# A change to a kernel

A Trainium2 kernel in raw Bass. Each change is traced through the code before it is run; then its result is given, and at the end why.

## The inputs

From the reference program:

~~~python
D_MODEL = 1024
BATCH = 1
SEQ = 512
DEPTH = 2
DEC_BATCH = 8
DEC_SEQ = 1
PAST_LEN = 512
PAGE_SIZE = 128
N_MIXERS = 2
N_HEADS = 16
HEAD_DIM = D_MODEL // N_HEADS
D_FF = 2816
CONV_WIDTH = 31
D_PLE = 256
Q_BLOCK = 128
RMS_EPS = 1e-6
LN_EPS = 1e-5
LOGIT_BIAS_INIT = -7.0
N_ATTN_LAYERS = (DEPTH + 1) // 2
N_CONV_LAYERS = DEPTH // 2
kernel_name = "stickbreaking_conformer_macaron_step"
~~~

The reference program's inputs, by name, type and shape:

~~~text
x_prompt: float32 [1, 512, 1024]
x_sample: float32 [8, 1, 1024]
cache_k: float32 [1, 40, 128, 16, 64]
cache_v: float32 [1, 40, 128, 16, 64]
state_conv: float32 [1, 8, 30, 1024]
page_table: int32 [8, 4]
p_prompt: float32 [2, 1, 512, 256]
p_sample: float32 [2, 8, 1, 256]
norm_ffn1: float32 [2, 1024]
ffn1_wg: float32 [2, 1024, 2816]
ffn1_wu: float32 [2, 1024, 2816]
ffn1_wd: float32 [2, 2816, 1024]
norm_mix: float32 [2, 1024]
attn_w_qkv: float32 [1, 1024, 3072]
attn_q_norm: float32 [1, 64]
attn_k_norm: float32 [1, 64]
attn_logit_bias: float32 [1, 16]
attn_w_o: float32 [1, 1024, 1024]
conv_w_in: float32 [1, 1024, 2048]
conv_w_dw: float32 [1, 31, 1024]
conv_b_dw: float32 [1, 1024]
conv_ln_g: float32 [1, 1024]
conv_ln_b: float32 [1, 1024]
conv_w_out: float32 [1, 1024, 1024]
norm_ffn2: float32 [2, 1024]
ffn2_wg: float32 [2, 1024, 2816]
ffn2_wu: float32 [2, 1024, 2816]
ffn2_wd: float32 [2, 2816, 1024]
norm_ple: float32 [2, 1024]
ple_w_gate: float32 [2, 1024, 1024]
ple_w_proj: float32 [2, 256, 1024]
~~~

## The kernel

This version passes the check below. Parts that the changes do not touch are left out, as marked.

~~~python
from contextlib import ExitStack
import concourse.bass as bass
from concourse import mybir
F32 = mybir.dt.float32
F32R = mybir.dt.float32r
BF16 = mybir.dt.bfloat16
I32 = mybir.dt.int32
ACT = mybir.ActivationFunctionType
ALU = mybir.AluOpType
AX = mybir.AxisListType
ds = bass.ds
P = 128
D = 1024
KD = D // P
# ... lines 15 to 19 left out
NS = 8
# ... lines 21 to 24 left out
NP = KD
PG = 4
UNITS = 5
TAPS = 31
PAD = TAPS - 1
# ... lines 30 to 42 left out
def build(nc, io):
    ctx = ExitStack()
    with ctx:
        def sb(name, shape, dt=F32):
            return ctx.enter_context(nc.sbuf_tensor(name, shape, dt))
        def sem(name):
            return ctx.enter_context(nc.semaphore(name))
# ... lines 50 to 90 left out
        (o_hi, o_lo, k_f, sg_p, sg_m, a_t, kc, vc, zs, runs, aw) = phase_memory(
            ("o_hi", [P, KD, T], F32R), ("o_lo", [P, KD, T], F32R), ("k_f", [P, T], F32),
            ("sg_p", [P, UNITS, TP], F32), ("sg_m", [P, 4, TP], F32), ("a_t", [P, 2, 4, 3, P], F32),
            ("kc", [P, PG, D], F32), ("vc", [P, PG, D], F32),
            ("zs", [P, 2, PG, NH], F32), ("runs", [P, PG, NH], F32), ("aw", [P, 2, PG, Q], F32))
        q_all, = phase_memory(("q_all", [P, KD, T], F32))
        conv_kept = (("g_last", [P, KD, PAD + NS], F32), ("y", [P, KD, T], F32), ("cv_tok", [PAD + NS, D], F32))
        g_last, y, cv_tok, mean_4, g_pad, g4, diag4, own_a, own_b, st_rows, st = phase_memory(
            *conv_kept, ("mean_4", [P, T], F32), ("g_pad", [P, 2, PAD + TP], F32), ("g4", [P, 2, 4, GW], F32), ("diag4", [P, KD, 4, GROUPS, Q], F32),
            ("own_a", [P, 2, TP], F32), ("own_b", [P, 2, TP], F32),
            ("st_rows", [4 * PAD, 2, D], F32), ("st", [P, KD, NS, PAD], F32))
# ... lines 102 to 111 left out
        q_bc = p_tok[:, :, :].rearrange("p n f -> p (n f)")
# ... lines 113 to 117 left out
        g_rows = nc.dram_tensor("g_rows", (2, P, PAD + TP), F32, kind="Internal").ap()
# ... lines 119 to 201 left out
        def load_slab(sp, n, j, src, kt):
            sp.wait_ge(slab_lo, n - 1)
            dst = w_raw[:, j, 0:kt * P].rearrange("p (k c) -> p k c", k=kt)
            sp.dma_start(dst, src).then_inc(slab_in[j], 16)
# ... lines 206 to 232 left out
        def x_post_dve(dve, at_, layer, which, m):
            dve.wait_ge(h_hi_ok, at_["xt"] + m + 1)
            dve.scalar_tensor_tensor(h_lo[:, ds(m, 1), :].rearrange("p a t -> p (a t)"),
                                     x[:, ds(m, 1), :].rearrange("p a t -> p (a t)"), gain_col(layer, which, m),
                                     h_hi[:, ds(m, 1), :].rearrange("p a t -> p (a t)").bitcast(F32),
                                     ALU.mult, ALU.subtract).then_inc(h_lo_ok, 1)
# ... lines 239 to 259 left out
        def scaled(dve, out, s, n):
            dve.wait_ge(slab_used, n + 1)
            dve.tensor_tensor(halves(out), slot(s), halves(rms[:, :]), ALU.mult).then_inc(evac, 1)
        def add_to_x(dve, s, n, m, factor):
            dve.wait_ge(slab_used, n + 1)
            xm = x[:, ds(m, 1), :].rearrange("p a (b n) -> p (a b) n", b=2)
            dve.scalar_tensor_tensor(xm, slot(s), factor, xm, ALU.mult, ALU.add).then_inc(evac, 1)
        def slab_src(w, m, k0=0, kt=KD):
            return w.rearrange("(k p) f -> p k f", p=P)[:, k0:k0 + kt, ds(m * P, P)]
        def up_sp(sp, a, layer, wg, wu):
            n0 = a["slab"]
            with sp.Fori(1 if n0 == 0 else 0, KF) as f:
                for j, w in ((0, wg), (1, wu)):
                    load_slab(sp, n0 + 2 * f + j, j, slab_src(w[layer], f), KD)
# ... lines 274 to 280 left out
        def hidden_dve(dve, a, f):
            dve.wait_ge(act_fn, a["fn"] + f + 1)
            dve.wait_ge(evac, a["tile"] + 2 * f + 2)
            dve.tensor_tensor(s_prod[:, :], s_act[:, :], s_up[:, :], ALU.mult).then_inc(prod_ok, 1)
# ... lines 285 to 288 left out
        def up_act(act, a, prev):
            n0 = a["slab"]
            for j in range(2) if prev else ():
                if n0:
                    split_hi(act, n0 + j, n0 // 2, j)
                elif j:
# ... lines 295 to 348 left out
        def to_x_sp(sp, a, spt, w, loaded=0):
            n0 = a["slab"]
            with sp.Fori(loaded // 2, KD * spt // 2) as step:
                m = 2 // spt * step
                for j in range(2):
                    src = slab_src(w, m, j * KH, KH) if spt == 2 else slab_src(w, m + j)
                    load_slab(sp, n0 + spt * m + j, j, src, KH if spt == 2 else KD)
# ... lines 356 to 419 left out
        def load_sp(sp):
# ... lines 421 to 430 left out
            for j, w in ((0, io["ffn1_wg"]), (1, io["ffn1_wu"])):
                sp.dma_start(w_raw[:, j, 0:KD * P].rearrange("p (k c) -> p k c", k=KD),
                             slab_src(w[0], 0)).then_inc(slab_in[j], 16)
# ... lines 434 to 495 left out
        def load_dve(dve):
# ... lines 497 to 511 left out
            dve.tensor_scalar(minus_bias[:, :], ps[:, 2, 1, 0:NH], -1.0, None, ALU.mult).then_inc(vec_ok, 1)
            dve.tensor_scalar(qk_gain[:, 0:1], qk_gain[:, 0:1], HD ** -0.5, None, ALU.mult).then_inc(vec_ok, 1)
# ... lines 514 to 558 left out
        k_cache_in = [sem(f"k_cache_in{g}") for g in range(PG)]
# ... lines 560 to 568 left out
        q_bc_in = sem("q_bc_in")
# ... lines 570 to 575 left out
        kq_ok = sem("kq_ok")
# ... lines 577 to 588 left out
        zw_ok = sem("zw_ok")
# ... lines 590 to 594 left out
        sv_ok = sem("sv_ok")
# ... lines 596 to 620 left out
        def attn_sp(sp):
            n0 = M["slab"]
            def kv(hp, c):
                load_slab(sp, n0 + NP + 2 * hp + c, c, qkv_src(1 + c, hp), KD)
            def page_of(cache, dst, done, b, g):
                page = sp.value_load(pages[0:1, b * PG + g:b * PG + g + 1], min_val=0, max_val=cache.shape[1] - 1)
                rows = cache[0].rearrange("n p h d -> n p (h d)")[ds(page, 1), :, :]
                sp.dma_start(dst[:, g, :], rows.rearrange("a p f -> p (a f)")).then_inc(done[g], 16)
            def k_page(b, g):
                page_of(io["cache_k"], kc, k_cache_in, b, g)
            def v_page(b, g):
                page_of(io["cache_v"], vc, v_cache_in, b, g)
            def q_spread(b):
                sp.dma_start(q_bc, q_rows[b:b + 1, :].broadcast_to([P, D])).then_inc(q_bc_in, 16)
            for m in range(NP):
                load_slab(sp, n0 + m, m % 2, qkv_src(0, m), KD)
            sp.wait_ge(first_in[3], 16)
            sp.wait_ge(slab_used, n0)
            for g in range(PG):
                k_page(0, g)
            for g in range(PG):
                v_page(0, g)
            for hp in range(2):
                for c in range(2):
                    kv(hp, c)
            for c in range(2):
                sp.wait_ge(qt_ok, c + 1)
                sp.dma_start(q_rows[:, c * TP:(c + 1) * TP], q_row[c]).then_inc(q_rows_in, 16)
            sp.wait_ge(q_rows_in, 32)
            q_spread(0)
            def next_keys(b):
                sp.wait_ge(kp_ok, kp_count(b - 1, PG - 1))
                if b > 1:
                    sp.wait_ge(kq_ok, PG * b - kp_count(b - 1, PG - 1))
                q_spread(b)
# ... lines 656 to 666 stand in the diff
                        v_page(hp - 1, g)
                if hp + 2 < NP:
                    kv(hp + 2, 1)
                elif hp + 2 == NP:
# ... lines 671 to 676 stand in the diff
                    for g in range(PG):
                        sp.wait_ge(zs_ok, 5 * (NS - 1) + g + 1)
                        page_of(io["cache_v"], kc, k_cache_in, NS - 1, g)
        def attn_pe(pe):
            n0, t0 = M["slab"], M["tile"]
            def part(n, j, s, kts, wait_k=None):
                return products(pe, slot(s), j, 0, kts, h_hi, h_lo, 0, kts[0] == 0, kts[-1] == KD - 1, wait_k)
            def whole(n, j, wait_k=None):
                pe.wait_ge(slab_lo, n + 1)
                pe.wait_ge(evac, t0 - n0 + n - 1)
                part(n, j, j, range(KD), wait_k).then_inc(slab_used, 1)
            def head_sums(m, c, s):
                pe.wait_ge(sq_qk, m + 1)
                for b in range(2):
                    ins = pe.matmul(ps[:, s, b, 0:HALF], head_ones[:, :], square[:, c, b * HALF:(b + 1) * HALF],
                                    start=True, stop=True)
                ins.then_inc(head_mm, 1)
            whole(n0, 0, lambda k: pe.wait_ge(h_lo_ok, M["xt"] - KD + k + 1))
            pe.wait_ge(evac, t0)
            stat_pe(pe, M)
            whole(n0 + 1, 1)
            head_sums(0, 0, 2)
            whole(n0 + 2, 0)
            pe.wait_ge(rms_ok, M["norm"] + 1)
            head_sums(1, 1, 3)
            whole(n0 + 3, 1)
            pe.wait_ge(head_log, 1)
            head_sums(2, 0, 2)
            with pe.Fori(2, NP // 2) as half:
                for j in range(2):
                    m = 2 * half + j
# ... lines 708 to 722 left out
            def k_turned(hp):
                if hp:
                    pe.wait_ge(zw_ok, 4 * hp)
# ... lines 726 to 732 left out
            def bank_free(hp, use):
# ... lines 734 to 741 left out
                elif use_ < OS:
                    pe.wait_ge(at_ok, UNITS * hp_ + use_ - TURNED + 1)
                elif use_ == OS:
# ... lines 745 to 800 left out
            def sample_values(b):
                pe.wait_ge(aw_ok, b + 1)
                pe.wait_ge(sv_ok, 2 * b)
                v = vc if b < NS - 1 else kc
                for g in range(PG):
                    if b < NS - 1:
                        pe.wait_ge(v_cache_in[g], 16 * b + 16)
                    else:
                        pe.wait_ge(k_cache_in[g], 16 * NS + 16)
                for c in range(2):
                    for g in range(PG):
                        ins = pe.matmul(sv_banks(b)[c][g * Q:(g + 1) * Q, :], aw[:, b % 2, g, :], v[:, g, c * TP:(c + 1) * TP],
                                        start=True, stop=True)
                ins.then_inc(sv_mm, 1)
            def sample_output(b):
                pe.wait_ge(sv_ok, 2 * b + 2)
# ... lines 817 to 824 left out
            def sample_sums(b):
                pe.wait_ge(zw_ok, 4 * b + 3)
                if b + 1 < NP:
                    pe.wait_ge(head_log, NP + b + 2)
                pe.matmul(cs_ps, from_here[:, :], sps[:, :, :].rearrange("p g c -> p (g c)"), start=True, stop=False)
                pe.matmul(cs_ps[:, 0:(PG - 1) * NH], ones[:, :],
                          runs[:, 0:PG - 1, :].rearrange("p g c -> p (g c)"), start=False, stop=True).then_inc(cs_mm, 1)
            def chunk(hp, c):
                s = c // 4
                n = n0 + NP + 2 * hp + 2 + s
                if c % 4 == 0:
                    pe.wait_ge(slab_lo, n + 1)
                    pe.wait_ge(evac, t0 + NP + 2 * hp + 1 + s)
                    if s:
                        pe.wait_ge(vt_ok, 2 * hp + 2)
                        if hp >= 2:
                            pe.wait_ge(sv_ok, 2 * hp - 2)
                    else:
                        pe.wait_ge(kt_ok, 2 * hp + 2)
                        if hp:
                            pe.wait_ge(zw_ok, 4 * hp)
# ... lines 846 to 851 left out
                        pe.wait_ge(o_lo_ok, hp)
                    products(pe, slot(s), s, 0, range(c % 4 * 2, min(c % 4 * 2 + 2, KD - 1)), o_hi, o_lo, 0,
                             c % 4 == 0, False, None, (0,))
            whole(n0 + NP, 0)
            pe.wait_ge(head_log, NP - 2)
            head_sums(NP - 1, 1, 3)
            whole(n0 + NP + 1, 1)
            k_sums(0)
            q_turned()
            k_turned(0)
            pe.wait_ge(const_ok, 10)
            for hp in range(NP - 1):
                scores(hp, (0, 1))
                scores(hp, (2, 3))
                v_turned(hp)
                scores_last(hp)
                chunk(hp, 0)
                chunk(hp, 1)
                if hp >= 2:
                    pe.wait_ge(vt_ok, 2 * hp + 2)
                    sample_values(hp - 2)
                chunk(hp, 2)
                chunk(hp, 3)
                turned(hp, 0)
                turned(hp, 1)
                turned(hp, 2)
                turned(hp, 3)
                chunk(hp, 4)
                k_sums(hp + 1)
                turned(hp, 4)
                chunk(hp, 5)
                if hp >= 2:
                    sample_output(hp - 2)
                output_a(hp)
                sample_sums(hp)
                chunk(hp, 6)
                output_b(hp)
                k_turned(hp + 1)
                chunk(hp, 7)
            hp = NP - 1
            scores(hp, (0, 1))
            scores(hp, (2, 3))
            v_turned(hp)
            scores_last(hp)
            chunk(hp, 0)
            chunk(hp, 1)
            pe.wait_ge(vt_ok, 2 * hp + 2)
            sample_values(hp - 2)
            chunk(hp, 2)
# ... lines 901 to 918 stand in the diff
            chunk(hp, 7)
            sample_output(hp)
        def attn_out_pe(pe):
            n0, t0 = at["mixout", 0]["slab"], at["mixout", 0]["tile"]
            pe.wait_ge(o_lo_ok, NP)
            for m in range(2):
                products(pe, slot(m), m, 0, range(KD - 1, KD), o_hi, o_lo, 0, False, True, None, (0,))
            pe.wait_ge(os_lo_ok, NS)
            for m in range(2):
                products(pe, slot(m), m, 0, range(KD), o_hi, o_lo, 0, True, True, None, (1,)).then_inc(slab_used, 1)
            with pe.Fori(1, KD // 2) as half:
                for j in range(2):
                    m = 2 * half + j
                    pe.wait_ge(slab_lo, n0 + m + 1)
                    pe.wait_ge(evac, t0 + m - 1)
                    products(pe, slot(j), j, 0, range(KD), o_hi, o_lo, 0, True, True).then_inc(slab_used, 1)
        def attn_act(act, prev):
            n0, t0 = M["slab"], M["tile"]
            def squares(m, src, c, t):
                act.wait_ge(evac, t + 1)
                act.activation(square[:, c, :], src[:, :], ACT.Square).then_inc(sq_qk, 1)
            def factor(m, s, dst):
                if not isinstance(m, int) or m:
                    act.wait_ge(head_r, m)
                act.wait_ge(head_mm, m + 1)
                act.activation(halves(log_ms[:, :]), slot(s), ACT.Ln, scale=1.0 / HD, bias=eps[:, 0:1]).then_inc(head_log, 1)
                act.wait_ge(head_log, m + 1)
                act.activation(dst[:, :], log_ms[:, :], ACT.Exp, scale=-0.5).then_inc(head_r, 1)
            def q_step(m, half, j):
                split_hi(act, n0 + m, n0 // 2 + half, j)
                squares(m - 2, q_at(j), j, t0 + m - 2)
# ... lines 950 to 1026 left out
            def sample_exp(b):
                act.wait_ge(zw_ok, 4 * b + 4)
# ... lines 1029 to 1032 left out
            def sample_softplus(b):
                act.wait_ge(zs_ok, 5 * b + 5)
                if b:
                    act.wait_ge(zw_ok, 4 * b - 3)
# ... lines 1037 to 1050 left out
            def next_v(hp):
                split_hi(act, n0 + NP + 2 * hp + 3, (n0 + NP) // 2 + hp + 1, 1)
# ... lines 1053 to 1056 left out
            for hp in range(NP - 1):
# ... lines 1058 to 1063 left out
                next_v(hp)
# ... lines 1065 to 1088 left out
            next_v(hp)
# ... lines 1090 to 1102 left out
        def attn_dve(dve, prev_evac, prev_lo):
            n0, t0 = M["slab"], M["tile"]
            def normed(m, dst, src, factor, c):
                dve.wait_ge(head_r, m + 1)
                dve.scalar_tensor_tensor(dst, src[:, :], qk_gain[:, c:c + 1], factor[:, :],
                                         ALU.mult, ALU.mult).then_inc(qk_ok, 1)
# ... lines 1109 to 1111 left out
            def q_step(m, j):
                if not isinstance(m, int) or m > 4:
                    dve.wait_ge(qk_ok, m - 3)
                elif m == 4:
# ... lines 1116 to 1123 left out
                prev_lo(j)
            dve.wait_ge(rms_ok, M["norm"] + 1)
            for m in range(2, 6):
                q_step(m, m % 2)
            with dve.Fori(3, NP // 2 + 1) as half:
                for j in range(2):
                    q_step(2 * half + j, j)
            q_normed(NP - 1, 1)
            def k_evac(hp):
                dve.wait_ge(qk_ok, NP + hp)
                scaled(dve, k_raw[:, :], 0, n0 + NP + 2 * hp)
            def v_evac(hp):
                if hp:
                    dve.wait_ge(vt_mm, hp)
                scaled(dve, v_f[:, :], 1, n0 + NP + 2 * hp + 1)
            def ready(hp):
                dve.wait_ge(evac, t0 + NP + 2 * hp + 1)
                if hp:
                    dve.wait_ge(z_mm, UNITS * hp)
                    dve.wait_ge(kt_mm, hp)
                normed(NP + hp, k_f[:, :], k_raw, qk_r, 1)
            def later_product(hp, u):
                n = UNITS * hp + u
                dve.wait_ge(sm_ok, n + 1)
                for hd, i, c in UNIT[u]:
                    m = sg_m[:, n % 4, c:c + (i + 1) * P][:, ::-1]
                    ins = dve.tensor_tensor_scan(m, m, zero[:, :].broadcast_to([P, (i + 1) * P]), 1.0, ALU.mult, ALU.max)
                ins.then_inc(scan_ok, 1)
            def weights(hp, u):
                n = UNITS * hp + u
                dve.wait_ge(scan_ok, n + 1)
# ... lines 1155 to 1167 stand in the diff
                    dve.wait_ge(zw_ok, 4 * b - 4)
                dve.tensor_reduce(zs[:, b % 2, g, :], kc[:, g, :].rearrange("p (h d) -> p h d", d=HD),
                                  AX.X, ALU.add).then_inc(zs_ok, 1)
            def page_bias(b):
                z = zs[:, b % 2, :, :]
                dve.wait_ge(zs_ok, 5 * b + 4)
                dve.tensor_tensor(z, z, bias[:, :].unsqueeze(1).broadcast_to([P, PG, NH]), ALU.add).then_inc(zs_ok, 1)
            def page_sums(b):
                dve.wait_ge(ls_ok, 3 * b + 3)
                if b:
                    dve.wait_ge(cs_mm, b)
                dve.scalar_tensor_tensor(sps[:, :, :], zs[:, b % 2, :, :], 0.0, ls[:, :, :],
                                         ALU.max, ALU.add).then_inc(zw_ok, 1)
                dve.wait_ge(zw_ok, 4 * b + 1)
                dve.tensor_tensor(runs[:, 1, :], sps[:, 2, :], sps[:, 3, :], ALU.add).then_inc(zw_ok, 1)
                dve.tensor_copy(runs[:, 2, :], sps[:, 3, :])
                dve.wait_ge(zw_ok, 4 * b + 2)
                dve.tensor_tensor(runs[:, 0, :], runs[:, 1, :], sps[:, 1, :], ALU.add).then_inc(zw_ok, 1)
            def page_weights(b):
                z = zs[:, b % 2, :, :].rearrange("p g c -> p (g c)")
                dve.wait_ge(cs_mm, b + 1)
                dve.tensor_tensor(z, z, cs_ps, ALU.subtract).then_inc(zw_ok, 1)
            def sample_own(b):
                dve.wait_ge(sv_mm, b + 1)
                if b:
                    dve.wait_ge(os_mm, b)
                for c in range(2):
                    dve.tensor_tensor(own_heads[c].rearrange("p j (h d) -> p j h d", d=HD),
                                      sv_banks(b)[c].rearrange("p (j h d) -> p j h d", j=2, d=HD),
                                      head_at[:, c * KD:(c + 1) * KD].rearrange("p (j h) -> p j h", j=2).unsqueeze(
                                          3).broadcast_to([P, 2, 4, HD]),
                                      ALU.mult).then_inc(sv_ok, 1)
            def sample_lo(b):
                dve.wait_ge(os_hi_ok, b + 1)
                dve.tensor_tensor(sample_at(o_lo, b), os_at(b), sample_at(o_hi, b).bitcast(F32),
                                  ALU.subtract).then_inc(os_lo_ok, 1)
            def next_k(hp):
                split_lo(dve, n0 + NP + 2 * hp + 4, 0)
            def next_v(hp):
                split_lo(dve, n0 + NP + 2 * hp + 3, 1)
            def pair_lo(hp):
                dve.wait_ge(o_hi_ok, hp + 1)
                dve.tensor_tensor(o_lo[:, ds(hp, 1), 0:TP].rearrange("p a t -> p (a t)"), bank(hp, OUT),
                                  o_hi[:, ds(hp, 1), 0:TP].rearrange("p a t -> p (a t)").bitcast(F32),
                                  ALU.subtract).then_inc(o_lo_ok, 1)
# ... lines 1213 to 1221 stand in the diff
                later_product(hp, 2)
                weights(hp, 1)
                later_product(hp, 3)
# ... lines 1225 to 1243 stand in the diff
                    if hp >= 2:
# ... lines 1245 to 1250 stand in the diff
                    next_v(hp)
                    page_sums(hp)
                    page_weights(hp)
                    sample_own(hp - 1)
                    sample_lo(hp - 2)
                    sample_lo(hp - 1)
                    pair_lo(hp)
                    sample_own(hp)
                    sample_lo(hp)
        def attn_pool(pool):
            pool.wait_ge(slab_used, M["slab"])
            pool.memset(aw[:, :, :, :], 0.0).then_inc(aw_set, 1)
            for b in range(NS):
                if not on_gpsimd(b, PG - 1):
                    continue
                pool.wait_ge(q_bc_in, 16 * b + 16)
                if b:
                    pool.wait_ge(a_ok, UNITS * b)
                for g in range(PG):
                    if on_gpsimd(b, g):
                        pool.wait_ge(k_cache_in[g], 16 * b + 16)
                        pool.tensor_tensor(kc[:, g, :], kc[:, g, :], q_bc, ALU.mult).then_inc(kp_ok, 1)
        C = at["mix", 1]
        state_in = sem("state_in")
        state_mm = sem("state_mm")
        state_ok = sem("state_ok")
        g_ok = sem("g_ok")
        g4_in = [sem("g4_in0"), sem("g4_in1")]
        diag4_ok = sem("diag4_ok")
        diag_rows_in = sem("diag_rows_in")
        diag4_in = [sem(f"diag4_in{k}") for k in range(KD)]
        taps_mm = sem("taps_mm")
        own_ok = sem("own_ok")
        y_ok = sem("y_ok")
        sum_ok = sem("sum_ok")
        st_prod = sem("st_prod")
        ys_ok = sem("ys_ok")
        ln_mm = sem("ln_mm")
        yc_ok = sem("yc_ok")
        ysq_ok = sem("ysq_ok")
        var_ok = sem("var_ok")
        yn_ok = sem("yn_ok")
        c_fn = sem("c_fn")
        c_hi_ok = sem("c_hi_ok")
        c_lo_ok = sem("c_lo_ok")
        tail_mm = sem("tail_mm")
# ... lines 1297 to 1302 stand in the diff
            def both(k):
                for c in range(2):
                    src = io["conv_w_in"][0].rearrange("(k p) f -> p k f", p=P)[:, :, ds(c * D + k * P, P)]
                    load_slab(sp, n0 + 2 * k + c, c, src, KD)
            def diag_back(k):
                sp.dma_start(diag4[:, k, :, :, :].rearrange("p g i c -> p (g i c)"), diag_rows[k]).then_inc(diag4_in[k], 16)
            both(0)
            both(1)
            sp.wait_ge(slab_used, n0)
            sp.wait_ge(diag_rows_in, 16 * KD)
            diag_back(0)
            diag_back(1)
            sp.dma_start(st_rows[:, :, :], io["state_conv"][0].rearrange("(a b) w f -> a (b w) f", a=2).rearrange(
                "a r f -> r a f")).then_inc(state_in, 16)
# ... lines 1317 to 1327 stand in the diff
        def conv_tail_sp(sp):
            sp.wait_ge(tail_ok, 1)
            sp.dma_start(io["new_conv_prompt"][0, 0], cv_tok[0:PAD, :]).then_inc(conv_out, 16)
            sp.dma_start(io["new_conv_sample"][0, :, PAD - 1, :], cv_tok[PAD:, :]).then_inc(conv_out, 16)
        def conv_pe(pe):
            n0, t0 = C["slab"], C["tile"]
            def tile(k, c, wait_h=False):
                pe.wait_ge(slab_lo, n0 + 2 * k + c + 1)
                pe.wait_ge(evac, t0 + 2 * k + c - 1)
                wait_k = (lambda k: pe.wait_ge(h_lo_ok, C["xt"] - KD + k + 1)) if wait_h else None
                products(pe, slot(c), c, 0, range(KD), h_hi, h_lo, 0, True, True, wait_k).then_inc(slab_used, 1)
            def taps_pe(k):
                pe.wait_ge(g4_in[k % 2], 64 * (k // 2 + 1))
                pe.wait_ge(diag4_in[k], 16)
                if k < 2:
                    pe.wait_ge(state_ok, 3)
                else:
                    pe.wait_ge(y_ok, k - 1)
                for i in range(GROUPS):
                    for g in range(4):
                        ins = pe.matmul(ps[g * Q:(g + 1) * Q, 3, k % 2, :], diag4[:, k, g, i, :],
                                        g4[:, k % 2, g, 4 * i:4 * i + TP], start=i == 0, stop=i == GROUPS - 1)
                ins.then_inc(taps_mm, 1)
            def across(s, src, first=True, last=True):
                for b in range(2):
                    ins = pe.matmul(slot(s)[:, b, :], ones[:, :], src[:, b * HALF:(b + 1) * HALF], start=first, stop=last)
                if last:
                    ins.then_inc(ln_mm, 1)
            tile(0, 0, True)
            pe.wait_ge(evac, t0)
            stat_pe(pe, C)
# ... lines 1359 to 1361 left out
            R = 4 * PAD
            for s in range(2):
                if s:
                    pe.wait_ge(rms_ok, C["norm"] + 1)
                for k in range(s * 4, s * 4 + 4):
                    for a in range(2):
                        ins = pe.transpose(ps[:, 2 + s, k // 2 % 2, (k % 2) * 2 * R + a * R:(k % 2) * 2 * R + (a + 1) * R],
                                           st_rows[:, a, k * P:(k + 1) * P], ident[0:R, 0:R])
# ... lines 1370 to 1381 left out
            for k in range(KD):
                ins = pe.transpose(ps[0:PAD + NS, 0, k // 4, k % 4 * P:(k % 4 + 1) * P], g_last[:, k, :], ident[:, :])
# ... lines 1384 to 1395 left out
        def conv_out_sp(sp):
# ... lines 1397 to 1401 left out
            for m in range(4, KD):
                load_slab(sp, CO["slab"] + m, m % 2, slab_src(w, m), KD)
# ... lines 1404 to 1466 left out
        def conv_act(act, prev):
# ... lines 1468 to 1494 left out
            act.activation(cv_tok[:, :], ps[0:PAD + NS, 0, :, :].rearrange("p b t -> p (b t)"), ACT.Copy).then_inc(tail_ok, 1)
# ... lines 1496 to 1509 left out
        def conv_dve(dve, prev_evac, prev_lo):
# ... lines 1511 to 1515 left out
            dve.memset(g_pad[:, :, 0:PAD], 0.0).then_inc(state_ok, 1)
            dve.wait_ge(rms_ok, C["norm"] + 1)
            def state():
                for s in range(2):
                    dve.wait_ge(state_mm, s + 1)
                    for b in range(2):
                        ins = dve.tensor_copy(st[:, s * 4 + b * 2:s * 4 + b * 2 + 2, :, :],
                                              ps[:, 2 + s, b, 0:2 * NS * PAD].rearrange("p (k b w) -> p k b w", k=2, b=NS))
                    ins.then_inc(state_ok, 1)
            def state_sum():
                dve.wait_ge(state_ok, 3)
                dve.tensor_tensor(st[:, :, :, :], st[:, :, :, :],
                                  taps[:, 0:PAD * KD].rearrange("p (w k) -> p k w", k=KD).unsqueeze(2).broadcast_to(
                                      [P, KD, NS, PAD]), ALU.mult).then_inc(st_prod, 1)
# ... lines 1530 to 1536 left out
            def gated(k):
# ... lines 1538 to 1540 left out
                dve.tensor_tensor(g_pad[:, k % 2, PAD:PAD + TP], s_up[:, 0:TP], s_act[:, 0:TP], ALU.mult).then_inc(g_ok, 1)
                dve.tensor_tensor(g_last[:, k, :], s_up[:, TP - PAD:T], s_act[:, TP - PAD:T], ALU.mult).then_inc(g_ok, 1)
# ... lines 1543 to 1548 left out
            def own_taps(k):
                o0 = (TAPS - TAPS_PE) * k
                for i, w in enumerate(range(TAPS_PE, TAPS)):
                    acc = (own_a, own_b)[i % 2][:, k % 2, :]
                    src = g_pad[:, k % 2, w:w + TP]
                    if i < 2:
                        dve.wait_ge(g_ok, 2 * k + 1)
                        ins = dve.tensor_scalar(acc, src, tap(w, k), gains[:, 8 * KD + k:8 * KD + k + 1] if i == 0 else None,
                                                ALU.mult, *((ALU.add,) if i == 0 else ()))
                    else:
                        dve.wait_ge(own_ok, o0 + i - 1)
                        ins = dve.scalar_tensor_tensor(acc, src, tap(w, k), acc, ALU.mult, ALU.add)
                    ins.then_inc(own_ok, 1)
            def finish(k):
# ... lines 1563 to 1568 left out
                dve.scalar_tensor_tensor(y[:, k, TP:T], g_last[:, k, PAD:], tap(PAD, k), y[:, k, TP:T], ALU.mult, ALU.add)
# ... lines 1570 to 1578 left out
            for k in range(1, KD):
# ... lines 1580 to 1591 left out
                if k == 5:
                    dve.wait_ge(ln_mm, 1)
                    dve.tensor_scalar(halves(mean_4[:, :]), slot(2), 2.0 / D, None, ALU.mult).then_inc(mean_4_ok, 1)
# ... lines 1595 to 1603 left out
            dve.scalar_tensor_tensor(halves(dev[:, :]), slot(2), 1.0 / D, halves(mean_4[:, :]),
                                     ALU.mult, ALU.subtract).then_inc(off_ok, 1)
            def centred(k):
# ... lines 1607 to 1609 left out
                if k < 5:
                    yk = halves(y[:, k, :])
                    dve.scalar_tensor_tensor(yk, slot(2), 1.0 / D, yk, ALU.mult, ALU.subtract).then_inc(yc_ok, 1)
# ... lines 1613 to 1617 left out
            dve.wait_ge(ln_mm, 3)
            dve.wait_ge(off_ok, 2)
            dve.scalar_tensor_tensor(halves(s_gate[:, :]), slot(1), 1.0 / D, halves(s_act[:, :]),
                                     ALU.mult, ALU.subtract).then_inc(off_ok, 1)
            dve.tensor_scalar(halves(dev[:, :]), slot(2), 1.0 / D, None, ALU.mult).then_inc(mean_ok, 1)
            centred(3)
            centred(4)
            dve.wait_ge(var_ok, 2)
            for k in range(KD):
                dve.wait_ge(yc_ok, k + 1)
                dve.scalar_tensor_tensor(y[:, k, :], y[:, k, :], -1.0, s_up[:, :], ALU.mult, ALU.mult).then_inc(yn_ok, 1)
                if 0 < k < 4:
                    centred(k + 4)
                if k:
                    conv_lo(dve, k - 1)
            conv_lo(dve, KD - 1)
        def conv_lo(dve, k):
            dve.wait_ge(c_hi_ok, k + 1)
            dve.tensor_tensor(c_lo[:, k, :], y[:, k, :], c_hi[:, k, :].bitcast(F32), ALU.subtract).then_inc(c_lo_ok, 1)
        def conv_pool(pool):
            pass
        def diags_pool(pool):
            n0 = at["up1", 1]["slab"]
            pool.wait_ge(slab_used, n0)
            pool.wait_ge(taps_rows_in, 16)
            for j in range(4):
                pool.dma_start(tap4[j * Q:(j + 1) * Q, :, :, :].rearrange("p g k i -> p g (k i)"),
                               taps_rows.rearrange("(g c) (j r) -> j c g r", g=4, j=4)[j]).then_inc(tap4_in, 16)
            pool.tensor_tensor(ident4[:, :], ident[:, 0:Q], ident[:, Q:2 * Q], ALU.add).then_inc(ident4_ok, 1)
            for g in (2, 3):
                pool.wait_ge(ident4_ok, g - 1)
# ... lines 1649 to 1654 stand in the diff
                    pool.wait_ge(diag_rows_in, 16 * k)
                pool.tensor_tensor(diag_made[:, :, :, :], ident4[:, :].unsqueeze(1).unsqueeze(1).broadcast_to([P, 4, GROUPS, Q]),
                                   tap4[:, :, k, :].unsqueeze(3).broadcast_to([P, 4, GROUPS, Q]), ALU.mult).then_inc(diag4_ok, 1)
                pool.wait_ge(diag4_ok, k + 1)
                pool.dma_start(diag_rows[k], diag_made[:, :, :, :].rearrange("p g i c -> p (g i c)")).then_inc(diag_rows_in, 16)
        def conv_sums_pool(pool):
            def add_y(k):
                pool.wait_ge(y_ok, k + 1)
                if k == 0:
                    pool.wait_ge(stat_mm, C["norm"] + 1)
                    pool.tensor_copy(y_sum[:, :], y[:, 0, :]).then_inc(y_sum_ok, 1)
                else:
                    pool.wait_ge(y_sum_ok, k)
                    if k == 4:
                        pool.wait_ge(ln_mm, 1)
                    pool.tensor_tensor(y_sum[:, :], y_sum[:, :], y[:, k, :], ALU.add).then_inc(y_sum_ok, 1)
            def add_d(k):
                pool.wait_ge(ysq_ok, k + 1)
                if k == 0:
                    pool.wait_ge(rms_ok, C["norm"] + 1)
                    pool.tensor_copy(d_sum[:, :], square[:, 0, :]).then_inc(d_sum_ok, 1)
                else:
                    pool.wait_ge(d_sum_ok, k)
                    pool.tensor_tensor(d_sum[:, :], d_sum[:, :], square[:, k % 2, :], ALU.add).then_inc(d_sum_ok, 1)
            def shifted(k):
                pool.wait_ge(g_ok, 2 * k + 1)
                if k >= 2:
                    pool.wait_ge(taps_mm, k - 1)
                pool.dma_start(g_rows[k % 2], g_pad[:, k % 2, :]).then_inc(g_rows_in, 16)
                pool.wait_ge(g_rows_in, 16 * k + 16)
                for j in range(4):
# ... lines 1686 to 1696 left out
        def ple_sp(sp, a, layer):
# ... lines 1698 to 1702 left out
            with sp.Fori(0, KD // 2) as half:
                for j in range(2):
                    load_slab(sp, n0 + 2 + 2 * half + j, j, slab_src(io["ple_w_gate"][layer], 2 * half + j), KD)
# ... lines 1706 to 1760 left out
        def ple_act(act, a, layer, prev):
# ... lines 1762 to 1791 left out
            for m in range(KD):
# ... lines 1793 to 1801 left out
                elif m >= 4:
# ... lines 1803 to 1810 left out
        def ple_dve(dve, a, layer, prev_evac, prev_lo):
# ... lines 1812 to 1830 left out
            for m in range(KD):
# ... lines 1832 to 1838 left out
                dve.tensor_tensor(s_prod[:, :], s_act[:, :], pp[:, m, :], ALU.mult).then_inc(prod_x, 1)
                dve.wait_ge(prod_x, KD * layer + m + 1)
                dve.tensor_tensor(x[:, m, :], x[:, m, :], s_prod[:, :], ALU.add).then_inc(x_new, 1)
            if layer == 0:
                for m in range(2, KD):
                    x_post_dve(dve, a, 1, 0, m)
                split_lo(dve, n0 + 3 + KD, 1)
        def ple_pool(pool, a):
            for m in range(KD):
                x_add_pool(pool, a, m, m % 2, m == 0)
        block = ctx.enter_context(nc.Block())
        LAYERS = range(2)
        @block.sync
        def _(sp):
            load_sp(sp)
            for layer in LAYERS:
                up_sp(sp, at["up1", layer], layer, io["ffn1_wg"], io["ffn1_wu"])
                to_x_sp(sp, at["down1", layer], 2, io["ffn1_wd"][layer])
                if layer == 0:
                    attn_sp(sp)
                    to_x_sp(sp, at["mixout", 0], 1, io["attn_w_o"][0], loaded=2)
                    sp.wait_ge(kp_ok, kp_count(NS - 1, PG - 1))
                    sp.wait_ge(kq_ok, PG * NS - kp_count(NS - 1, PG - 1))
                    sp.wait_ge(k_out, 32 * NP)
                    sp.wait_ge(v_out, 32 * NP)
                    load_p(sp, 0)
                else:
                    conv_sp(sp)
                    conv_out_sp(sp)
                    conv_tail_sp(sp)
                up_sp(sp, at["up2", layer], layer, io["ffn2_wg"], io["ffn2_wu"])
                to_x_sp(sp, at["down2", layer], 2, io["ffn2_wd"][layer])
# ... lines 1871 to 1877 stand in the diff
        def _(pool):
            load_pool(pool)
            add_squares_pool(pool, L)
            for layer in LAYERS:
                if layer == 1:
                    diags_pool(pool)
                add_squares_pool(pool, at["down1", layer])
                (attn_pool, conv_pool)[layer](pool)
                if layer == 1:
                    conv_sums_pool(pool)
                add_squares_pool(pool, at["mixout", layer])
                add_squares_pool(pool, at["down2", layer])
                if layer == 0:
                    ple_pool(pool, at["ple", 0])
        after = {}
        for layer in LAYERS:
            after["up1", layer] = after_up(at["up1", layer])
            after["up2", layer] = after_up(at["up2", layer])
            after["down1", layer] = after_to_x(at["down1", layer], 2, layer, 1, 0.5)
            after["mixout", layer] = after_to_x(at["mixout", layer], 1, layer, 2, 1.0)
            after["down2", layer] = after_to_x(at["down2", layer], 2, layer, 3, 0.5)
        load_act_part, load_lo_part = after_load()
        @block.scalar
        def _(act):
            load_act(act)
            for layer in LAYERS:
                up_act(act, at["up1", layer], load_act_part(act) if layer == 0 else None)
                to_x_act(act, at["down1", layer], 2, layer, 1, after["up1", layer][0](act))
                (attn_act, conv_act)[layer](act, after["down1", layer][0](act))
                if layer == 0:
                    act.wait_ge(k_out, 32 * NP)
                    act.wait_ge(v_out, 32 * NP)
# ... lines 1910 to 1916 stand in the diff
        @block.vector
        def _(dve):
            load_dve(dve)
            for layer in LAYERS:
                up_dve(dve, at["up1", layer], nothing, load_lo_part(dve) if layer == 0 else None)
                to_x_dve(dve, at["down1", layer], 2, layer, 1, 0.5, after["up1", layer][1](dve), after["up1", layer][2](dve))
                (attn_dve, conv_dve)[layer](dve, after["down1", layer][1](dve), after["down1", layer][2](dve))
                if layer == 0:
                    to_x_dve(dve, at["mixout", 0], 1, 0, 2, 1.0, None, None)
                else:
                    conv_out_dve(dve)
                up_dve(dve, at["up2", layer], after["mixout", layer][1](dve), after["mixout", layer][2](dve))
                to_x_dve(dve, at["down2", layer], 2, layer, 3, 0.5, after["up2", layer][1](dve), after["up2", layer][2](dve))
                ple_dve(dve, at["ple", layer], layer, after["down2", layer][1](dve), after["down2", layer][2](dve))
        @block.tensor
        def _(pe):
            load_pe(pe)
            for layer in LAYERS:
                U1, U2 = at["up1", layer], at["up2", layer]
                up_pe(pe, U1)
                down_pe(pe, at["down1", layer], U1["hid"])
                (attn_pe, conv_pe)[layer](pe)
                if layer == 0:
                    attn_out_pe(pe)
                else:
                    conv_out_pe(pe)
                up_pe(pe, U2)
                down_pe(pe, at["down2", layer], U2["hid"])
                ple_pe(pe, at["ple", layer], layer)
_INS = ("x_prompt", "x_sample", "cache_k", "cache_v", "state_conv", "page_table", "p_prompt", "p_sample",
        "norm_ffn1", "ffn1_wg", "ffn1_wu", "ffn1_wd", "norm_mix", "attn_w_qkv", "attn_q_norm", "attn_k_norm",
        "attn_logit_bias", "attn_w_o", "conv_w_in", "conv_w_dw", "conv_b_dw", "conv_ln_g", "conv_ln_b",
        "conv_w_out", "norm_ffn2", "ffn2_wg", "ffn2_wu", "ffn2_wd", "norm_ple", "ple_w_gate", "ple_w_proj")
_OUTS = (("y_prompt", (1, 512, 1024)), ("y_sample", (8, 1, 1024)),
         ("new_k_prompt", (1, 1, 512, 16, 64)), ("new_v_prompt", (1, 1, 512, 16, 64)),
         ("new_k_sample", (1, 8, 1, 16, 64)), ("new_v_sample", (1, 8, 1, 16, 64)),
         ("new_conv_prompt", (1, 1, 30, 1024)), ("new_conv_sample", (1, 8, 30, 1024)))
# ... lines 1954 to 1959 left out
    arrays, io = {}, {}
# ... lines 1961 to 1963 left out
        io[name] = nc.dram_tensor(f"in_{name}", a.shape, _mybir.dt.from_np(a.dtype), kind="ExternalInput").ap()
    for name, shape in _OUTS:
        io[name] = nc.dram_tensor(f"out_{name}", shape, _mybir.dt.float32, kind="ExternalOutput").ap()
# ... lines 1967 to 1969 left out
~~~

## The check

Each version is built for the chip and then run in the instruction-level simulator with its race detector on. The run must end, and the outputs must be finite and agree with the reference within bounds. A version can fail by a data race, a semaphore race, a deadlock, NaN or inf, wrong values, a read of memory that it has not written, or a refusal by the build. The simulator fills memory that was never written with NaN and refuses most reads of bytes that still belong to an earlier tile.

## Change 1, to the kernel above

~~~diff
--- before.py
+++ after.py
@@ -656,11 +656,13 @@
                 for g in range(PG):
                     sp.wait_ge(zs_ok, 5 * (b - 1) + g + 1)
                     k_page(b, g)
+            def first_part(hp):
+                if hp < NP:
+                    kv(hp, 0)
+                elif hp == NP:
+                    load_slab(sp, n0 + 3 * NP, 0, slab_src(io["attn_w_o"][0], 0), KD)
+            first_part(2)
             for hp in range(NP):
-                if hp + 2 < NP:
-                    kv(hp + 2, 0)
-                elif hp + 2 == NP:
-                    load_slab(sp, n0 + 3 * NP, 0, slab_src(io["attn_w_o"][0], 0), KD)
                 if hp >= 2:
                     sp.wait_ge(sv_mm, hp - 1)
                     for g in range(PG):
@@ -671,6 +673,7 @@
                     load_slab(sp, n0 + 3 * NP + 1, 1, slab_src(io["attn_w_o"][0], 1), KD)
                 if hp == 0:
                     next_keys(1)
+                first_part(hp + 3)
                 if hp + 2 < NS:
                     next_keys(hp + 2)
                 elif hp + 2 == NS:
@@ -901,18 +904,18 @@
             chunk(hp, 3)
             turned(hp, 0)
             turned(hp, 1)
-            pe.wait_ge(sv_ok, 2 * hp - 2)
-            sample_sums(hp)
             turned(hp, 2)
             turned(hp, 3)
             chunk(hp, 4)
             turned(hp, 4)
-            pe.wait_ge(zw_ok, 4 * NS)
-            sample_values(hp - 1)
+            pe.wait_ge(sv_ok, 2 * hp - 2)
             sample_output(hp - 2)
             output_a(hp)
             chunk(hp, 5)
+            sample_sums(hp)
             chunk(hp, 6)
+            pe.wait_ge(zw_ok, 4 * NS)
+            sample_values(hp - 1)
             output_b(hp)
             sample_output(hp - 1)
             sample_values(hp)
@@ -1155,13 +1158,16 @@
                 dve.wait_ge(sg_ok, n + 1)
                 dve.tensor_tensor(sg_p[:, u, 0:TP - 1], sg_p[:, u, 0:TP - 1], sg_m[:, n % 4, 1:TP],
                                   ALU.mult).then_inc(a_ok, 1)
-            def page_scores(b, g):
+            def page_products(b, g):
+                dve.wait_ge(q_bc_in, 16 * b + 16)
+                dve.wait_ge(k_cache_in[g], 16 * b + 16)
+                dve.tensor_tensor(kc[:, g, :], kc[:, g, :], q_bc, ALU.mult).then_inc(kq_ok, 1)
+            def page_scores(b, g, made=False):
                 if on_gpsimd(b, g):
                     dve.wait_ge(kp_ok, kp_count(b, g))
                 else:
-                    dve.wait_ge(q_bc_in, 16 * b + 16)
-                    dve.wait_ge(k_cache_in[g], 16 * b + 16)
-                    dve.tensor_tensor(kc[:, g, :], kc[:, g, :], q_bc, ALU.mult).then_inc(kq_ok, 1)
+                    if not made:
+                        page_products(b, g)
                     dve.wait_ge(kq_ok, PG * b + g + 1 - kp_count(b, g))
                 if b >= 2:
                     dve.wait_ge(aw_ok, b - 1)
@@ -1213,9 +1219,9 @@
             k_evac(0)
             split_lo(dve, n0 + NP + 2, 0)
             ready(0)
+            v_evac(0)
             for hp in range(NP):
                 more = hp + 1 < NP
-                v_evac(hp)
                 later_product(hp, 0)
                 later_product(hp, 1)
                 weights(hp, 0)
@@ -1225,19 +1231,21 @@
                 weights(hp, 2)
                 later_product(hp, 4)
                 weights(hp, 3)
+                if more:
+                    next_v(hp)
+                    k_evac(hp + 1)
                 if hp >= 2:
                     sample_own(hp - 2)
                 weights(hp, 4)
                 if more:
-                    k_evac(hp + 1)
-                    next_v(hp)
                     next_k(hp)
                     if hp == 0:
                         for g in range(PG):
                             page_scores(0, g)
                         page_bias(0)
-                    page_scores(hp + 1, 0)
+                    page_products(hp + 1, 0)
                     ready(hp + 1)
+                    page_scores(hp + 1, 0, True)
                     page_sums(hp)
                     page_scores(hp + 1, 1)
                     page_weights(hp)
@@ -1245,6 +1253,7 @@
                         sample_lo(hp - 2)
                     page_scores(hp + 1, 2)
                     pair_lo(hp)
+                    v_evac(hp + 1)
                     page_scores(hp + 1, 3)
                     page_bias(hp + 1)
                 else:
@@ -1297,6 +1306,7 @@
         tail_ok = sem("tail_ok")
         conv_out = sem("conv_out")
         early_mm = sem("early_mm")
+        state_out = sem("state_out")
         mean_ok = sem("mean_ok")
         def conv_sp(sp):
             n0 = C["slab"]
@@ -1317,11 +1327,8 @@
             both(2)
             sp.wait_ge(state_in, 16)
             for b in range(NS // 2):
-                rows = st_rows[b * PAD + 1:(b + 1) * PAD, :, :]
-                out = io["new_conv_sample"][0].rearrange("(a b) w f -> b w a f", a=2)
                 both(b + 3)
                 diag_back(b + 2)
-                sp.dma_start(out[b, 0:PAD - 1, :, :], rows).then_inc(conv_out, 16)
             both(KD - 1)
             for k in range(KD - 3, KD - 1):
                 diag_back(k + 1)
@@ -1649,6 +1656,7 @@
                 pool.tensor_tensor(ident4[:, :], ident4[:, :], ident[:, g * Q:(g + 1) * Q], ALU.add).then_inc(ident4_ok, 1)
             pool.wait_ge(ident4_ok, 3)
             pool.wait_ge(tap4_in, 64)
+            pool.dma_start(io["new_conv_sample"][0][:, 0:PAD - 1, :], io["state_conv"][0][:, 1:PAD, :]).then_inc(state_out, 16)
             for k in range(KD):
                 pool.wait_ge(slab_used, n0 + 4 * k + 4)
                 if k:
@@ -1871,7 +1879,8 @@
                 ple_sp(sp, at["ple", layer], layer)
             sp.wait_ge(k_out, 32 * NP)
             sp.wait_ge(v_out, 32 * NP)
-            sp.wait_ge(conv_out, 96)
+            sp.wait_ge(conv_out, 32)
+            sp.wait_ge(state_out, 16)
             sp.wait_ge(y_out[0], 16 * (KD // 2 + 1))
             sp.wait_ge(y_out[1], 16 * (KD // 2))
         @block.gpsimd
@@ -1910,7 +1919,7 @@
                     to_x_act(act, at["mixout", 0], 1, 0, 2, None)
                 else:
                     conv_out_act(act)
-                    act.wait_ge(conv_out, 96)
+                    act.wait_ge(conv_out, 32)
                 up_act(act, at["up2", layer], after["mixout", layer][0](act))
                 to_x_act(act, at["down2", layer], 2, layer, 3, after["up2", layer][0](act))
                 ple_act(act, at["ple", layer], layer, after["down2", layer][0](act))
~~~

### Trace

**Step 1. Hunks in order.**
- SP, attention: `kv(hp,0)` moves one trip ahead as `first_part`. Touches `w_raw[:,0]`, `slab_in[0]` and the wait on `slab_lo`.
- PE, last pair: `sample_sums(7)`, `sample_values(6)` and the `sv_ok`/`zw_ok` waits move. Touches `cs_ps`, `sv_banks`, `cs_mm`, `sv_mm`.
- DVE: `page_products` is split out of `page_scores`. Touches `kc`, `q_bc`, `kq_ok`.
- DVE: `v_evac(0)` goes before the loop and `v_evac(hp+1)` after `pair_lo(hp)`. `next_v(hp)` and `k_evac(hp+1)` go before `sample_own(hp-2)`. The product of page 0 stays ahead of `ready(hp+1)`; the rest of `page_scores(hp+1, 0)` goes behind it.
- Conv: four SP stores out of `st_rows` become one Pool DMA, DRAM to DRAM, on new `state_out`. `conv_out` waits go from 96 to 32.

**Step 2. SP slab order.** Are all slabs still loaded once, in order? `first_part(2)` comes first. Trips 0 to 5 then call `first_part(3)` to `first_part(8)`; 8 equals NP and loads the first `attn_w_o` slab. Trips 6 and 7 call 9 and 10, which do nothing. `kv(hp+2,1)` still sits between, so the sequence is (2,0),(2,1),(3,0) and so on. `kv(hp+3,0)` has n = n0+NP+2hp+6 and waits for `slab_lo` n-1, so slab n-2 = n0+NP+2hp+4 must be split. That is exactly `next_k(hp)`. For hp=5, `first_part(8)` has n = n0+24 and needs slab n0+22; `next_k(5)` splits n0+8+10+4 = n0+22. `w_raw` is free in every case.

**Step 3. Can the early SP wait block the key loads?** In trip 0, SP does `kv(2,1)` (needs `next_v(0)`), `next_keys(1)`, `first_part(3)` (needs `next_k(0)`), `next_keys(2)`. DVE runs `next_v(0)`, `k_evac(1)`, `weights(0,4)`, `next_k(0)`, the page scores of sample 0, then `page_products(1,0)`, which needs `q_bc_in` 32. That comes from `next_keys(1)`, whose k pages wait only for scores earlier on DVE. In trip 3, `first_part(6)` needs `next_k(3)`; `page_products(4,0)` needs the `q_spread(4)` issued by SP in trip 2. `next_keys(5)` needs scores of b=4, made after `next_k(3)`. No cycle there.

**Step 4. Order of counted increments on DVE.** `evac` must go K, V, K, V. `k_evac(0)`, `v_evac(0)`, then in trip hp `k_evac(hp+1)` and `v_evac(hp+1)`: kept. `slab_lo` goes `next_v(hp)` = +2hp+3, then `next_k(hp)` = +2hp+4: kept. In trip 7 `more` is false and the else branch still has `next_v(7)` for slab n0+25.

**Step 5. Does `v_evac(hp+1)`, now inside trip hp, deadlock?** It waits for `slab_used` n0+NP+2hp+4, the V product ending in `chunk(hp,7)`, the last PE item of the trip. In front of it on PE are `sample_sums(hp)` (`zw_ok` 4hp+3), `output_b(hp)` and `k_turned(hp+1)` (`zw_ok` 4hp+4). `page_sums(hp)`, `page_weights(hp)`, `ready(hp+1)` and `pair_lo(hp)` all precede the evacuation on DVE. What follows it, `page_scores(hp+1,3)` and `page_bias(hp+1)`, feeds `sample_softplus(hp+1)`, whose `ls` is wanted by `page_sums(hp+1)` one trip later. Overwriting `v_f` is held by `vt_mm` hp+1, which is inside `v_evac`. No printed wait turns back.

**Step 6. `next_v(hp)` before `weights(hp,4)`.** It needs the ACT split of that slab. Might ACT do that only after copying unit 4? PE has `chunk(hp,4)`, which waits for `slab_lo` of this very slab, ahead of `turned(hp,4)`. A copy of unit 4 ahead of ACT's `next_v` would have hung the passing order too, so ACT splits first. A remaining question is `next_v` before `k_evac(hp+1)`: if ACT took the squares of `k_raw` for hp+1 before its own `next_v`, the two would block. Lines 1058 to 1063 are left out, so this stays open.

**Step 7. `k_evac(hp+1)` before `sample_own(hp-2)`.** It waits for the product of `chunk(hp,3)`. Ahead of that PE has `sample_values(hp-2)`, which asks `sv_ok` 2hp-4, made by `sample_own(hp-3)` in trip hp-1. `chunk(hp,4)` may now see its slab and evacuation early, yet slot 1 is shared with the sample values. The explicit `pe.wait_ge(sv_ok, 2 * hp - 2)` for hp>=2 guards it. `k_raw` is guarded by `qk_ok` NP+hp+1.

**Step 8. Split page product.** The Trainium skill (the Vector engine page) says DVE program order does not make a read after write safe. `page_scores(b,0,True)` still waits for `kq_ok` PG*b+1-kp_count(b,0), and `page_products` holds both input waits. The count does not change. If `on_gpsimd(b,0)` were true for some b>=1, both engines would multiply page 0; its definition is left out. The skipped `kq_ok` wait at b=1 suggests that sample 0 lies wholly on Pool, and sample 0 never uses the direct call. Trips call it for b = 1 to 7 only.

**Step 9. PE last pair.** Is `sv_ok` 12 missing before something? `chunk(7,4)` already waits for it (2·7-2 = 12). DVE runs `sample_own(5)`, `weights(7,4)`, `next_v(7)`, `page_sums(7)` (`zw_ok` 31), then `page_weights(7)`, waiting for `cs_mm` 8. PE reaches `sample_sums(7)` after chunk 4, turned 4, `sample_output(5)`, `output_a(7)`, chunk 5. Chunk 4 needs `slab_lo` n0+26 = `next_v(7)`, and the rest needs `weights(7,4)` and `sample_own(5)`. All precede `page_weights(7)`.

`sample_values(6)` still follows `zw_ok` 32, so a reuse of the `cs_ps` bank is held. Its own waits are `aw_ok` 7, `sv_ok` 12 and `v_cache_in[g]` 112. DVE's `sample_own(6)` wants `sv_mm` 7 and `os_mm` 6, both earlier on PE than anything needing `sv_ok` 14. `sample_values(7)` keeps its place, with `k_cache_in` 144 = eight key loads and one value load.

**Step 10. ACT in the last pair.** `sample_exp(7)` waits for `zw_ok` 32, now behind `turned(7,4)` and `output_a(7)`. If ACT placed that exp before a copy that `output_a(7)` waits for, there would be a cycle. Lines 1090 to 1102 are left out. The ordinary trips already have `sample_sums` after `output_a`, so the new order matches a working one.

**Step 11. Conv store.** Old rows `b*PAD+1 .. (b+1)*PAD` are state rows 1 to 29 of each sample; the new slice is `[:, 1:PAD, :]` into `[:, 0:PAD-1, :]`, [8,29,1024] on both sides. SP writes row 29 only, so the bytes are disjoint. The source is an input, with no producer. `conv_out` had 4·16+2·16 = 96 and now has 2·16 = 32; both waits are changed. `state_out` 16 is waited for at the end. A DRAM copy from Pool is an ordinary software-descriptor DMA. `st_rows` loses a reader, so no guard is lost, and PE's transposes keep theirs.

**Step 12. Weighing.** No printed line yields a race, a wrong count or wrong bytes. The riskiest new access is the early write of `v_f` and read of slot 1 by `v_evac(hp+1)`, closed by `vt_mm` and `slab_used` inside it. The remaining risk is a deadlock through unprinted ACT order, in steps 6 and 10. The forecast is a pass.

Verdict before the run: it passes the check (chance of passing: 77 in 100).

### Result

The version passed the check.

## Why change 1 passed

A near version deadlocked:

~~~text
DeadlockException: Deadlock detected!
simulate(): machine quiescent with 9 timeline(s) still parked — deadlock:
  Core 0: DVE waits for PE, PE waits for DVE.
  The program has branches, so an instruction said to be still to come may never run.
  Core 0: DVE is stuck at I-4290 (TensorTensor, kernel.py:262): slab_used (Sem104) is 71 and must be >= 72. PE I-7654 (Matmult, kernel.py:221) would add 1, but comes 17 instructions after I-7637, where PE is stuck; 92 more instructions would add to it.
[cut]
~~~

From that version to this one:

~~~diff
--- before.py
+++ after.py
@@ -887,12 +887,9 @@
                     sample_output(hp - 2)
                 output_a(hp)
-                if hp:
-                    sample_sums(hp)
+                sample_sums(hp)
                 chunk(hp, 6)
                 output_b(hp)
                 k_turned(hp + 1)
                 chunk(hp, 7)
-                if not hp:
-                    sample_sums(hp)
             hp = NP - 1
             scores(hp, (0, 1))
@@ -1252,6 +1249,5 @@
                     page_sums(hp)
                     page_scores(hp + 1, 1)
-                    if hp:
-                        page_weights(hp)
+                    page_weights(hp)
                     if hp >= 2:
                         sample_lo(hp - 2)
@@ -1259,6 +1255,4 @@
                     pair_lo(hp)
                     v_evac(hp + 1)
-                    if not hp:
-                        page_weights(hp)
                     page_scores(hp + 1, 3)
                     page_bias(hp + 1)
~~~

The change could most easily have broken at `v_evac(hp + 1)`, now inside DVE trip hp. It waits for `slab_used` n0+NP+2hp+4, which PE raises at the end of `chunk(hp, 7)`. Just before that chunk, PE runs `k_turned(hp + 1)`, with `pe.wait_ge(zw_ok, 4 * hp)` at 4(hp+1). The last of those increments comes from `page_weights(hp)`, which itself needs `cs_mm` hp+1 from `sample_sums(hp)`.

The passing order satisfies both directions: PE runs `sample_sums(hp)` before `k_turned(hp + 1)`, and DVE runs `page_weights(hp)` before `v_evac(hp + 1)`.

For hp=0 the near version put `sample_sums(0)` after `chunk(0, 7)` and `page_weights(0)` after `v_evac(1)`. The message has DVE in a `TensorTensor` wanting `slab_used` 72 at 71. With n0 = 44+16 = 60, that is 60+8+4, so it is `v_evac(1)`. PE is stuck 17 instructions before the matmul that would add 1, likely at `k_turned(1)` waiting for `zw_ok` 4; the message does not name PE's semaphore. Moving only one of the two calls back would still leave a cycle (not run). The deciding rule is from the code: each engine meets its waits in program order.

On a chip. No chip run of this version is shown, and a pass in the simulator leaves that open.

The trace in hindsight. Step 5 decided it: it set `k_turned(hp+1)` (`zw_ok` 4hp+4) before `chunk(hp,7)` and placed `page_weights(hp)` ahead of the evacuation. It omitted that `page_weights(hp)` also needs `cs_mm` hp+1 from `sample_sums(hp)`.

Step 3 is false in "k pages wait only for scores earlier on DVE": `next_keys(1)` first waits for `kp_ok` at `kp_count(0, PG - 1)`, raised by Pool.

Steps 6 and 10 rested on left-out ACT lines. The run settles that their order does not deadlock. Step 7's shared slot 1 rests on the unprinted `sv_banks`, and step 8's sample 0 on the unprinted `on_gpsimd`. The run shows no fault there but does not prove either guess.

To carry over. When an evacuation moves ahead into the trip that makes its product, list every wait the producing engine passes before that product. Check that each increment of the evacuating engine that these waits need, directly or in turn, stands before the moved wait, and that each one of the producing engine stands before the wait that needs it.
